# A change to a kernel

A Trainium2 kernel in raw Bass. Each change is traced through the code before it is run; then its result is given, and at the end why.

## The inputs

From the reference program:

~~~python
D_MODEL = 1024
BATCH = 1
SEQ = 128
DEPTH = 2
DEC_BATCH = 1
DEC_SEQ = 512
PAST_LEN = 128
GRID_W = 64
N_BRANCH = 3
BRANCH_W = D_MODEL // 2
HY_ORDER = 2
HY_WIDTH = BRANCH_W
HY_POS_BANDS = 16
HY_POS_DIM = 1 + 2 * HY_POS_BANDS
HY_FILT_HIDDEN = 64
HY_DECAY_TARGET = 1e-2
HY_FAST_DECAY = 0.3
HY_SLOW_DECAY = 1.5
NA_HEADS = 8
NA_HEAD_DIM = BRANCH_W // NA_HEADS
NA_WIN_ROWS = 8
NA_WIN_COLS = 16
DA_HEADS = 8
DA_HEAD_DIM = BRANCH_W // (2 * DA_HEADS)
DA_V_DIM = 2 * DA_HEAD_DIM
D_FF = -(-(8 * D_MODEL) // (3 * 256)) * 256
IN_W = 3 * HY_WIDTH + 3 * BRANCH_W + 3 * BRANCH_W + N_BRANCH * D_MODEL
ROPE_BASE = 10000.0
EPS = 1e-6
Q_BLOCK = 128
NEG_INF = -1e30
kernel_name = 'hybrid_diffusion_trunk_step'
~~~

The reference program's inputs, by name, type and shape:

~~~text
x_prompt: float32 [1, 128, 1024]
x_sample: float32 [1, 512, 1024]
cache_na_k: float32 [1, 2, 128, 8, 64]
cache_na_v: float32 [1, 2, 128, 8, 64]
cache_da_k: float32 [1, 2, 128, 8, 64]
cache_da_v: float32 [1, 2, 128, 8, 64]
c: float32 [1, 1024]
c_ctx: float32 [1024]
w_ada: float32 [2, 1024, 6144]
b_ada: float32 [2, 6144]
norm_mix: float32 [2, 1024]
norm_ffn: float32 [2, 1024]
w_in: float32 [2, 1024, 7680]
hy_conv_w: float32 [2, 3, 1536]
hy_conv_b: float32 [2, 1536]
hy_filt_w1: float32 [2, 33, 64]
hy_filt_b1: float32 [2, 64]
hy_filt_w2: float32 [2, 64, 64]
hy_filt_b2: float32 [2, 64]
hy_filt_w3: float32 [2, 64, 2048]
hy_filt_freq: float32 [2, 64]
hy_bias: float32 [2, 2, 512]
na_rpb: float32 [2, 8, 15, 31]
da_lambda: float32 [2, 4, 32]
da_subln: float32 [2, 64]
w_lift: float32 [2, 3, 512, 1024]
w_out: float32 [2, 1024, 1024]
w_ffn_in: float32 [2, 1024, 5632]
w_ffn_out: float32 [2, 2816, 1024]
norm_final: float32 [1024]
~~~

## The kernel

This version passes the check below. Parts that the changes do not touch are left out, as marked.

~~~python
import math
from contextlib import ExitStack
import numpy as np
import concourse.bass as bass
from concourse import mybir
F32 = mybir.dt.float32
F32R = mybir.dt.float32r
BF16 = mybir.dt.bfloat16
ALU = mybir.AluOpType
ACT = mybir.ActivationFunctionType
AX = mybir.AxisListType.X
DEPTH = 2
D = 1024
KD = D // 128
C = 128
L = 512
T = C + L
HALF = T // 2
NT = T // 128
BW = 512
KB = BW // 128
HEADS = 8
GW = 64
ROWS = L // GW
BLK = 16
DFF = 2816
KF = DFF // 128
KFH = KF // 2
FEAT = 33
HID = 64
EPS = 1e-6
NEG = -1e30
DA_SCALE = 32 ** -0.5
# ... lines 34 to 36 left out
N_FIN, N_FOUT = 2 * KFH, KFH
# ... lines 38 to 46 left out
N_ADA1, N_ADA2 = 3 * KD, 5 * KD
ADA_SLOTS = (2, 3, 4)
# ... lines 49 to 51 left out
HI_ON_ACT = range(S_NA + 1, S_NA + N_NA)
NA_BLOCKS = [[0, 1], [0, 1, 2], [1, 2, 3], [2, 3]]
NA_BIAS0 = [2, 1, 1, 0]
# ... lines 55 to 60 stand in the diff
    ctx = ExitStack()
    with ctx:
        def sem(name):
            return ctx.enter_context(nc.semaphore(name))
        top = [-(-nc.sbuf_base // 32) * 32]
        def keep(name, shape, dt):
            size = int(np.prod(shape[1:])) * (2 if dt == BF16 else 4)
            t = nc.alloc_sbuf_tensor_at(name, list(shape), dt, offset=top[0])
            top[0] += -(-size // 32) * 32
            return t
# ... lines 71 to 77 left out
        ones = keep("ones", [128, 128], F32)
# ... lines 79 to 88 left out
        linvs = keep("linvs", [128, DEPTH, 16], F32)
        mx = keep("mx", [128, 4], F32)
        sums = keep("sums", [128, 2, 40], F32)
        rsum = keep("rsum", [128, 2, 40], F32)
        sum2, rsum2 = (t[:, :, :].rearrange("p a n -> p (a n)") for t in (sums, rsum))
        coef = keep("coef", [128, 4], F32)
        lamt = keep("lamt", [128, 72], F32)
# ... lines 96 to 101 stand in the diff
            off = base + int(round(kib * 1024))
            assert off % 4 == 0 and off + size <= nc.sbuf_usable_end, (name, off + size)
# ... lines 104 to 114 stand in the diff
        isin = at("isin", 88, [128, 4, L // 2])
        cctab = at("cctab", 100, [128, C])
        cstab = at("cstab", 100.5, [128, C])
        csinv = at("csinv", 101, [128, C])
# ... lines 119 to 140 stand in the diff
        zt = at("zt", 101.5, [128, NT, BW])
        yhy_hi = at("yhy_hi", 101.5, [128, KB, T], F32R)
        rawu = [at(f"rawu{i}", 111.5 + 2.625 * i, [128, TW + 2]) for i in range(2)]
        yr = [at(f"yr{i}", 111.5 + 4 * i, [128, 2, BW]) for i in range(NT)]
# ... lines 145 to 185 left out
        PS = ctx.enter_context(nc.psum_tensor("PS", [128, 8, 512], F32))
# ... lines 187 to 190 left out
        def pair(p):
            return PS[:, 2 * p:2 * p + 2, 0:HALF]
        def halves(ap):
            return ap.rearrange("p (h n) -> p h n", h=2)
# ... lines 195 to 198 left out
        s_ones = sem("ones_in")
        s_cin = sem("cond_in")
        s_xin = sem("x_in")
        s_const = sem("consts_in")
        s_fpar = sem("filter_params_in")
        s_fw3 = [sem(f"filter_w3_in{i}") for i in range(DEPTH)]
# ... lines 205 to 208 left out
        s_csig = sem("cond_sigmoid")
        s_cs = sem("cond_silu")
# ... lines 211 to 223 stand in the diff
        s_tab = sem("tables_in")
        ada_in = [[sem(f"ada_in{s}{i}") for i in range(ADA_SLOTS[s])] for s in range(3)]
        ada_used = [sem(f"ada{s}_used") for s in range(3)]
        s_cond = [sem("cond1_in"), sem("cond2_in")]
        s_modr = sem("mod_ready")
        s_sq = sem("squares")
# ... lines 230 to 333 left out
        def blocks_of(ap):
            return ap.rearrange("p (b r c) -> p b r c", b=4, c=BLK)
# ... lines 336 to 348 stand in the diff
                sp.dma_start(dst, src).then_inc(s_const, 16)
            def ada_load(m):
                j = m % ADA_SLOTS[0]
                if m >= ADA_SLOTS[0]:
                    sp.wait_ge(ada_used[0], m - ADA_SLOTS[0] + 1)
                sp.dma_start(ada[0][j][:, :], a["w_ada"][0, m]).then_inc(ada_in[0][j], 16)
            def strip_load(n):
# ... lines 356 to 366 stand in the diff
                strip_load(n)
            for k in (0, 4):
                sp.wait_ge(s_xo, k + 4)
                sp.dma_start(a["y"][:, k:k + 4, 0:HALF], xo[:, k:k + 4, 0:HALF]).then_inc(s_out, 16)
            for k in range(0, KD, 2):
                sp.wait_ge(s_xo, KD + k + 2)
                sp.dma_start(a["y"][:, k:k + 2, HALF:T], xo[:, k:k + 2, HALF:T]).then_inc(s_out, 16)
            sp.wait_ge(s_out, 16 * 6)
        @block.gpsimd
        def _(pool):
            for n in range(DEPTH * STRIPS):
# ... lines 378 to 380 left out
                else:
# ... lines 382 to 390 left out
                    pool.drain()
                nc.gpsimd.tensor_tensor(lo, raw, hi, ALU.subtract).then_inc(w_split, 1)
        @block.tensor
        def _(pe):
# ... lines 395 to 429 left out
            def first_strips(lay, idx, pairs, done, nrm, between):
                n = lay * STRIPS + idx
                order = [(0, u, i - 2 * u) for i in range(KD + 2) for u in range(2) if 0 <= i - 2 * u < KD]
# ... lines 433 to 461 left out
                                    ins.then_inc(w_used, 1)
                ins.then_inc(done, 1)
# ... lines 464 to 470 stand in the diff
                pe.wait_ge(s_rd, 2 * nrm + h + 1)
# ... lines 472 to 547 stand in the diff
            for lay in range(DEPTH):
                first_strips(lay, S_UHY, (3, 0), (s_u, s_u), 2 * lay, (s_spev, 24 * DEPTH) if lay == 0 else None)
# ... lines 550 to 554 left out
                for o in range(2):
                    for i in range(NT):
# ... lines 557 to 564 left out
                        for c in range(KB):
                            src = uhy[:, c, 0:128] if i == 0 else \
# ... lines 567 to 569 left out
                    for fc in range(NT):
                        pe.wait_ge(s_zt, nth(lay, s_zt, 5 * o + (1 if fc == 0 else 5)))
                        if fc >= 2:
                            pe.wait_ge(s_y, nth(lay, s_y, 5 * o + fc - 1))
# ... lines 574 to 833 left out
        def _(act):
            A = nc.scalar.activation
            def norm_square(nrm, i, ready):
                k, cols = (i, slice(0, T)) if i < KD - 1 else (KD - 1, slice((i - 7) * HALF, (i - 6) * HALF))
# ... lines 838 to 844 stand in the diff
                  scale=1.0 / D).then_inc(s_rt, 1)
            def norm_high(nrm, i):
                k, shift = i % KD, 24 * (nrm % 2)
                act.wait_ge(s_t, 16 * nrm + i + 1)
                for sgm, cols in SEGMENTS[i // KD]:
                    ins = A(hhi[:, k, cols], tn[k % 3][:, cols], ACT.Identity, bias=mod[:, shift + k, sgm:sgm + 1])
                ins.then_inc(s_hi, 1)
            def norm_high_all(nrm, x_sem, x0):
                A(early[:, :], wcol[:, W_EPS:W_EPS + 1], ACT.Sqrt)
                for i in range(KD):
                    norm_square(nrm, i, (x_sem, x0 + i + 1))
                norm_root(nrm, 0)
                norm_square(nrm, KD, (x_sem, x0 + KD + 1))
                act.wait_ge(s_modr, nrm + 1)
                for i in range(16):
                    norm_high(nrm, i)
                    if i == 2:
                        norm_root(nrm, 1)
            def ada_load(s, n, lm):
                j = n % ADA_SLOTS[s]
# ... lines 865 to 884 stand in the diff
                u = 2 * lay + o
                g = 12 * u + n
                first = {("A", 0): 0, ("A", 1): 2, ("alt", 0): 1, ("alt", 1): 3}.get((kind, fc), (2 if kind == "A" else 7) + fc)
                first = 12 * u + first
                ps = PS[:, g % 4, :]
                act.wait_ge(s_sp, g + 1)
                def free(e):
                    if e >= N_HST:
                        act.wait_ge(s_spout[e % N_HST], 16 * (e // N_HST))
                if kind == "alt":
                    act.drain()
                    st = hst[first % N_HST]
                    A(st[0:1, :], ps[0:1, :], ACT.Copy, scale=0.5 / (L if fc else C)).then_inc(s_spev, 1)
                    part = 2
                else:
                    part = 0 if kind == "A" else 1
                    w = 1.0 / L
                    if fc < 2:
                        wc = ((W_CA, W_LA), (W_CB, W_LB))[part][fc]
                        w = wcol[:, wc:wc + 1]
                    free(first)
                    st = hst[first % N_HST]
                    ins = A(st[:, :], ps, ACT.Copy, scale=w)
                    if kind == "A" and fc < 2:
                        free(first + 1)
                        ins = A(hst[(first + 1) % N_HST][:, :], ps, ACT.Copy, scale=w)
# ... lines 911 to 934 stand in the diff
            act.wait_ge(s_csd, 16)
            act.wait_ge(s_const, 16 * 8)
            for lay in range(DEPTH):
# ... lines 938 to 940 left out
                for dst, src in ((fcos[:, :, :], a["fcos"]), (fsin[:, :, :], a["fsin"]),
                                 (icos[:, :, :], a["icos"]), (isin[:, :, :], a["isin"]), (cctab[:, :], a["cctab"]),
                                 (cstab[:, :], a["cstab"]), (csinv[:, :], a["csinv"])):
                    act.dma_start(dst, src).then_inc(s_tab, 16)
# ... lines 945 to 948 left out
                for n in range(12):
# ... lines 950 to 959 left out
                    A(g[:, 2:4], p1[:, 64:HALF].rearrange("p (b r c) -> p b r c", b=2, c=BLK),
                      ACT.Copy).then_inc(s_uraw, 1)
                for o in range(2):
# ... lines 963 to 976 left out
                    for c in range(KB):
# ... lines 978 to 981 left out
                        A(ztmp[c % 2][:, 0:T + 1], uhy[:, c, 0:T + 1], ACT.Copy,
                          scale=pars[:, lay, P_HB + 4 * o + c:P_HB + 4 * o + c + 1]).then_inc(s_zb, 1)
# ... lines 984 to 1002 left out
                for n in range(8):
                    strip_hi(lay * STRIPS + S_NA + n + 1)
                    act.wait_ge(s_nq, nth(lay, s_nq, n + 1))
                    dst, sc = (naq, -0.125) if n < 4 else (nak, 1.0)
# ... lines 1007 to 1019 left out
                for n in range(40):
# ... lines 1021 to 1025 left out
                    src = PS[:, n % 4, 0:nk] if qb == 0 else nap[n % 2][:, 0:nk]
# ... lines 1027 to 1070 left out
                def early_sigmoid(e):
# ... lines 1072 to 1074 left out
                    m, cols = r // 2, slice(r % 2 * HALF, (r % 2 + 1) * HALF)
# ... lines 1076 to 1097 left out
                A(ssq[:, :], ssq[:, :], ACT.Sqrt, bias=wcol[:, W_EPS:W_EPS + 1],
                  scale=1.0 / 64).then_inc(s_dsr, 1)
# ... lines 1100 to 1129 left out
                for f in range(2):
                    for j in range(KFH):
# ... lines 1132 to 1135 left out
                        A(halves(silu[j % 2][:, :]), pair(2 * (j % 2)), ACT.Silu).then_inc(s_silu, 1)
                        act.wait_ge(s_gact, nth(lay, s_gact, c + 1))
                        A(ahi[:, j, :], gact[j % 2][:, :], ACT.Copy).then_inc(s_ahi, 1)
# ... lines 1139 to 1150 left out
            norm_root(2 * DEPTH, 1)
        @block.vector
        def _(dve):
# ... lines 1154 to 1159 stand in the diff
                    V.tensor_tensor(ssum[:, :], sq[0][:, :], sq[1][:, :], ALU.add).then_inc(s_ssa, 2)
                else:
                    V.tensor_tensor(ssum[:, cols], ssum[:, cols], sq[k % 2][:, cols], ALU.add).then_inc(s_ssa, 1)
            def norm_recip(nrm, h):
                dve.wait_ge(s_rt, 2 * nrm + h + 1)
                V.reciprocal(rcol[:, h, :], rcol[:, h, :])
                dve.drain()
                if h:
                    dve.wait_ge(s_rs, 2 * nrm + h)
                V.tensor_tensor(rdiag[h][:, :, :], ident[:, :].unsqueeze(1).broadcast_to([128, 3, 128]),
                                rcol[:, h, :].unsqueeze(2).broadcast_to([128, 3, 128]), ALU.mult).then_inc(s_rd, 1)
# ... lines 1171 to 1198 left out
            def ada_dot(s, n, m):
                j = n % ADA_SLOTS[s]
                dve.wait_ge(ada_in[s][j], 16 * (n // ADA_SLOTS[s] + 1))
                for c in range(2):
                    dve.drain()
                    ins = V.tensor_tensor_reduce(adap[s][:, :], ada[s][j][:, :], cond[s][:, c, :], 1.0, 0.0,
                                                 ALU.mult, ALU.add, mraw[:, 2 * m + c:2 * m + c + 1])
                ins.then_inc(ada_used[s], 1)
            def modulation(lay, m0, m1):
                dve.drain()
# ... lines 1209 to 1211 left out
                dve.drain()
            def norm_scale(lay, w):
                g = pars[:, lay, P_NMIX + 8 * w:P_NMIX + 8 * w + 8].unsqueeze(2).broadcast_to([128, KD, 2])
# ... lines 1215 to 1312 stand in the diff
                    dve.drain()
                    lo, hi = uhy[:, c, LAT0:LAT0 + 256], uhy[:, c, LAT0 + 511:LAT0 + 255:-1]
                    V.tensor_tensor(zeo[:, c, 0, :], lo, hi, ALU.add)
                    V.tensor_tensor(zeo[:, c, 1, :], lo, hi, ALU.subtract).then_inc(s_zeo, 1)
                for n in range(12):
# ... lines 1318 to 1321 left out
                    dve.drain()
                    V.scalar_tensor_tensor(u, r[:, 0:T + 1], par[:, P_CW + n:P_CW + n + 1], u, ALU.mult, ALU.add)
                    dve.drain()
                    V.scalar_tensor_tensor(u, r[:, 2:T + 3], par[:, P_CW + 24 + n:P_CW + 25 + n], u,
                                           ALU.mult, ALU.add).then_inc(s_uconv, 1)
                    if n < 4:
                        fold(n)
                for o in range(2):
                    for fc in range(NT):
# ... lines 1331 to 1333 left out
                        dve.drain()
# ... lines 1335 to 1341 left out
                    for c in range(KB):
# ... lines 1343 to 1356 left out
                        dst = uhy[:, c, 0:T + 1] if o == 0 else t[:, 0:T + 1]
# ... lines 1358 to 1368 left out
                for d in range(3):
                    for h in range(HEADS):
                        off = 16 * d
                        src = rpbr[:, h, off:off + 7 * 31 + 16]
# ... lines 1373 to 1601 left out
            for h in range(2):
# ... lines 1603 to 1605 left out
                cols = slice(h * HALF, (h + 1) * HALF)
                for k in range(KD):
                    V.scalar_tensor_tensor(xo[:, k, cols], x[:, k, cols], nfin[:, k:k + 1], pair(2)[:, h, 0:HALF],
                                           ALU.mult, ALU.mult).then_inc(s_xo, 1)
SPECTRA = (("A", 0), ("alt", 0), ("A", 1), ("alt", 1), ("A", 2), ("A", 3), ("A", 4),
           ("B", 0), ("B", 1), ("B", 2), ("B", 3), ("B", 4))
N_A = 7
N_HST = 6
# ... lines 1614 to 1619 stand in the diff
    for bits in (10, 10):
        scale = 2.0 ** (bits - math.ceil(math.log2(rest)))
        part = math.floor(rest * scale) / scale
        parts.append(part)
        rest -= part
    return parts + [float(np.float32(rest))]
TWO_PI = _two_pi_parts()
# ... lines 1627 to 1632 stand in the diff
    n = {}
    n["ident"] = np.eye(128, dtype=f)
    n["ones"] = np.ones((128, 128), f)
    def tables(size):
        k = np.arange(size)
        ang = np.pi * ((k[:, None] * k[None, :]) % (2 * size)) / size
        cos, sin = np.cos(ang).astype(f), np.sin(ang).astype(f)
# ... lines 1640 to 1649 stand in the diff
    for name, m in (("cos", cos), ("sin", sin)):
        n["f" + name] = np.ascontiguousarray(m.reshape(2, 128, L).transpose(1, 0, 2))
        n["i" + name] = np.ascontiguousarray(m.T.reshape(4, 128, L // 2).transpose(1, 0, 2))
    for name, m in zip(("cctab", "cstab", "csinv"), tables(C)):
        n[name] = m
    feats, decays = [], []
    for size in (C, L):
        pos = np.arange(size, dtype=f)
# ... lines 1658 to 1666 stand in the diff
    for col, size in ((W_LA, L), (W_CA, C)):
        wc[:, col] = wc[:, col + 1] = 1.0 / size
        wc[0, col], wc[0, col + 1] = 0.5 / size, 0.0
# ... lines 1670 to 1677 left out
    ang = np.concatenate([(pos // GW).astype(f)[:, None] * inv, (pos % GW).astype(f)[:, None] * inv], axis=-1)
# ... lines 1679 to 1682 left out
    col = lambda b: BLK * b + np.arange(128) % BLK
    mask = np.zeros((128, 10, 128), f)
    for j, blocks in enumerate(NA_BLOCKS):
        cq = col(j)
        c0 = np.clip(cq - BLK // 2, 0, GW - BLK)
# ... lines 1688 to 1694 left out
def kernel(**inputs):
# ... lines 1696 to 1707 left out
    def cols(w, c0, k=KD):
        return w[:, c0:c0 + 128].reshape(k, 128, 128).transpose(1, 0, 2).reshape(128, -1)
    strips, adas = [], []
    for l in range(DEPTH):
# ... lines 1712 to 1723 left out
        for f in range(2):
            for j in range(KFH):
                c0 = 128 * (f * KFH + j)
                strips += [cols(wf, c0), cols(wf, DFF + c0)]
            rows = wg[f * KFH * 128:(f + 1) * KFH * 128].reshape(KFH, 128, KD, 128)
            tiles = rows.transpose(2, 0, 1, 3).reshape(N_FOUT, KD, 128, 128)
# ... lines 1730 to 1736 left out
    n["par"] = np.concatenate([np.concatenate([chunks(g[k][l]) for k in (
        "b_ada", "norm_mix", "norm_ffn", "hy_conv_w", "hy_conv_b", "hy_bias")], axis=1) for l in range(DEPTH)],
        axis=1).reshape(128, DEPTH, P_END)
    n["rep"] = np.concatenate([np.concatenate([
# ... lines 1741 to 1749 stand in the diff
        n[k] = g[k][0].reshape(DEPTH, 128, KB, 128).transpose(0, 3, 2, 1)
    apart = np.zeros((DEPTH, 4, 32, KB, 4, 128), np.float32)
# ... lines 1752 to 1775 left out
    shape = (1, DEPTH, C, HEADS, 64)
    return (y[None, 0:C], ys[None], nak.reshape(shape), nav.reshape(shape), dak.reshape(shape),
            dav.reshape(shape))
~~~

## The check

Each version is built for the chip and then run in the instruction-level simulator with its race detector on. The run must end, and the outputs must be finite and agree with the reference within bounds. A version can fail by a data race, a semaphore race, a deadlock, NaN or inf, wrong values, a read of memory that it has not written, or a refusal by the build. The simulator fills memory that was never written with NaN and refuses most reads of bytes that still belong to an earlier tile.

## Change 1, to the kernel above

~~~diff
--- before.py
+++ after.py
@@ -55,6 +55,8 @@
 MASK0 = [0, 2, 5, 8]
 DA_MAP = 896
 P_BADA, P_NMIX, P_NFFN, P_CW, P_CB, P_HB, P_END = 0, 48, 56, 64, 100, 112, 120
+F_W1, F_W2, F_VEC, F_LAY = 0, 64, 192, 195
+FP_SIGN, FP_TOP, FP_END = 2 * F_LAY, 2 * F_LAY + 1, 2 * F_LAY + 2
 R_SUB, R_LAM, R_LI, R_END = 0, 64, 192, 194
 W_LA, W_LB, W_CA, W_CB, W_EPS, W_M0, W_H0, W_END = 0, 1, 2, 3, 4, 5, 9, 11
 def build(nc, a):
@@ -96,6 +98,7 @@
         ssq = keep("ssq", [128, 40], F32)
         early = keep("early", [128, 1], F32)
         rcol = keep("rcol", [128, 2, 3], F32)
+        fbias = keep("fbias", [128, DEPTH, 2], F32)
         base = top[0]
         def at(name, kib, shape, dt=F32):
             size = int(np.prod(shape[1:])) * (2 if dt == BF16 else 4)
@@ -104,11 +107,12 @@
             return nc.alloc_sbuf_tensor_at(name, list(shape), dt, offset=off)
         hhi = at("hhi", 0, [128, KD, T], F32R)
         hlo = at("hlo", 20, [128, KD, T], F32R)
-        hfull = at("hfull", 0, [128, NT, 4, BW])
-        habs = at("habs", 40, [128, 2, 4, BW])
-        heo = at("heo", 56, [128, NT, 2, BW])
-        ctab = at("ctab", 76, [128, 4, L])
-        stab = at("stab", 84, [128, 4, L])
+        taps = at("taps", 0, [128, 2, 2, 4, BW])
+        tabs = at("tabs", 40, [128, 2, NT, BW])
+        fold4 = at("fold4", 60, [128, 4, 2, BW])
+        ctaps = at("ctaps", 76, [128, 2, 2, BW])
+        ctab = at("ctab", 84, [128, 2, L])
+        stab = at("stab", 88, [128, 2, L])
         fcos = at("fcos", 76, [128, 2, L])
         fsin = at("fsin", 80, [128, 2, L])
         icos = at("icos", 84, [128, 4, L // 2])
@@ -119,22 +123,23 @@
         decay = at("decay", 101, [128, NT, BW])
         hst = [at(f"hst{i}", 111 + 2 * i, [128, BW]) for i in range(N_HST)]
         feats = at("feats", 123, [FEAT, T])
-        farg = [at(f"farg{i}", 125.5 + 2.5 * i, [128, T]) for i in range(DEPTH)]
-        fk = at("fk", 130.5, [HID, T])
-        habst = at("habst", 133, [128, BW])
-        fw3 = at("fw3", 135, [128, 4, BW])
-        fw1 = [at(f"fw1{i}", 143 + 0.625 * i, [FEAT, HID]) for i in range(DEPTH)]
-        fw2 = [at(f"fw2{i}", 143.25 + 0.625 * i, [HID, HID]) for i in range(DEPTH)]
-        fvec = [at(f"fvec{i}", 143.5 + 0.625 * i, [HID, 3]) for i in range(DEPTH)]
-        ada = [[at(f"ada{s}{i}", k + 4 * i, [128, D]) for i in range(ADA_SLOTS[s])]
-               for s, k in enumerate((144.25, 140, 136.5))]
+        farg = at("farg", 125.5, [128, T])
+        fk = at("fk", 128, [128, T])
+        hid = [at(f"hid{i}", 130.5 + 2.5 * i, [128, T]) for i in range(DEPTH)]
+        fw3 = at("fw3", 135.5, [128, 2, 2, BW])
+        wsum = at("wsum", 143.5, [128, 2, BW])
+        fpar = at("fpar", 147.5, [128, FP_END])
+        ada = [[at(f"ada{s}{i}", k + d * i, [128, D]) for i in range(ADA_SLOTS[s])]
+               for s, (k, d) in enumerate(((127, 20.5), (140, 4), (136.5, 4)))]
         cond = [at(f"cond{s}", k, [128, 2, D]) for s, k in enumerate((92, 81, 124.5))]
-        adap = [at(f"adap{s}", k, [128, D]) for s, k in enumerate((130.5, 97, 132.5))]
+        adap = [at(f"adap{s}", k, [128, D]) for s, k in enumerate((123, 97, 132.5))]
         csig = at("csig", 40, [128, 2, D])
-        sq = [at(f"sq{i}", 40 + 2.5 * i, [128, T]) for i in range(2)]
+        sq_first = [at(f"sqf{i}", 135.5 + 2.5 * i, [128, T]) for i in range(2)]
+        ssum_first = at("ssumf", 140.5, [128, T])
+        sq_later = [at(f"sq{i}", 40 + 2.5 * i, [128, T]) for i in range(2)]
         rdiag = [at(f"rdiag{i}", 55 + 1.5 * i, [128, 3, 128]) for i in range(1)] * 2
         tn = [at(f"tn{i}", 47.5 + 2.5 * i, [128, T]) for i in range(3)]
-        ssum = at("ssum", 47.5, [128, T])
+        ssum_later = at("ssum", 47.5, [128, T])
         uhy = at("uhy", 40, [128, 12, TW])
         zeo = at("zeo", 92, [128, KB, 2, L // 2])
         yhy_lo = at("yhy_lo", 40, [128, KB, T], F32R)
@@ -211,13 +216,16 @@
         s_csd = sem("cond_in_dram")
         s_out = sem("outputs_out")
         s_fmm = sem("filter_mlp_sum")
+        s_fev = sem("filter_mlp_kept")
+        s_wts = sem("filter_weights")
+        s_abs = sem("filter_abs")
         s_farg = sem("filter_arg")
         s_fsin = sem("filter_sin")
         s_hmm = sem("filter_sum")
         s_hev = sem("filter_kept")
-        s_l1in = sem("filter_abs")
+        s_l1in = sem("filter_larger")
         s_l1 = sem("filter_l1")
-        s_heo = sem("filter_even_odd")
+        s_fold = sem("filter_folded")
         s_sp = sem("spectrum_sum")
         s_spev = sem("spectrum_kept")
         s_spout = [sem(f"spectrum_out{i}") for i in range(N_HST)]
@@ -336,13 +344,15 @@
         @block.sync
         def _(sp):
             sp.dma_start(feats[:, :], a["feats"]).then_inc(s_feats, 16)
+            sp.dma_start(fpar[:, :], a["fpar"]).then_inc(s_fpar, 16)
+            sp.dma_start(fw3[:, :, :, :], a["fw3"][0]).then_inc(s_fw3[0], 16)
             sp.dma_start(decay[:, :, :], a["decay"]).then_inc(s_decay, 16)
+            sp.dma_start(cond[0][:, :, :], a["cond"]).then_inc(s_cin, 16)
+            sp.dma_start(ones[:, :], a["ones"]).then_inc(s_ones, 16)
             for dst, src in ((ctab[:, :, :], a["ctab"]), (stab[:, :, :], a["stab"]),
                              (cctab[:, :], a["cctab"]), (cstab[:, :], a["cstab"])):
                 sp.dma_start(dst, src).then_inc(s_table, 16)
             sp.dma_start(wcol[:, :], a["wcol"]).then_inc(s_wcol, 16)
-            sp.dma_start(cond[0][:, :, :], a["cond"]).then_inc(s_cin, 16)
-            sp.dma_start(ones[:, :], a["ones"]).then_inc(s_ones, 16)
             for dst, src in ((pars[:, :, :], a["par"]), (reps[:, :, :], a["rep"]), (ident[:, :], a["ident"]),
                              (identb[:, :], a["identb"]), (maskb[:, :, :], a["maskb"]), (ropec[:, :], a["ropec"]),
                              (ropes[:, :], a["ropes"]), (nfin[:, :], a["nfin"])):
@@ -356,11 +366,13 @@
                 if n >= 3:
                     sp.wait_ge(w_used, n - 1)
                 sp.dma_start(wraw[n % 3][:, :, :].rearrange("p k n -> p (k n)"), a["w_strips"][n]).then_inc(w_in[n % 3], 16)
-            for m in range(ADA_SLOTS[0]):
-                ada_load(m)
             sp.dma_start(x[:, :, :], a["x_in"]).then_inc(s_xin, 16)
             for n in range(3):
                 strip_load(n)
+            sp.wait_ge(s_wts, DEPTH)
+            sp.wait_ge(s_fsin, 2 * DEPTH)
+            for m in range(ADA_SLOTS[0]):
+                ada_load(m)
             for m in range(ADA_SLOTS[0], N_ADA1):
                 ada_load(m)
             for n in range(3, DEPTH * STRIPS):
@@ -464,7 +476,7 @@
             def norm_sums(nrm, h):
                 pe.wait_ge(s_ssa, 9 * nrm + 8 + h)
                 for b, c0 in enumerate(BLOCKS):
-                    ins = pe.matmul(pair(2)[:, h, b:b + 1], ssum[:, h * HALF + c0:h * HALF + c0 + 128], ones[:, 0:1],
+                    ins = pe.matmul(pair(2)[:, h, b:b + 1], (ssum_later if nrm else ssum_first)[:, h * HALF + c0:h * HALF + c0 + 128], ones[:, 0:1],
                                     start=True, stop=True)
                 ins.then_inc(s_ss, 1)
             def norm_spread(nrm, h):
@@ -472,76 +484,87 @@
                 for b, c0 in enumerate(BLOCKS):
                     ins = pe.matmul(pair(2)[:, h, c0:c0 + 128], ones[:, :], rdiag[h][:, b, :], start=True, stop=True)
                 ins.then_inc(s_rs, 1)
-            def mlp(lay, n):
-                w, src = (fw1[lay], feats) if n == 0 else (fw2[lay], farg[lay])
+            def mlp(lay, n, p):
+                par = fpar[:, F_LAY * lay:F_LAY * lay + F_LAY]
+                w, src = (par[0:FEAT, F_W1:F_W2], feats[:, :]) if n == 0 else (par[0:HID, F_W2:F_VEC], farg[0:HID, :])
                 if n:
-                    pe.wait_ge(s_fsin, lay + 1)
+                    pe.wait_ge(s_fsin, 2 * lay + 1)
                 for h in range(2):
-                    ins = pe.matmul(PS[0:HID, 2 * lay + h, 0:HALF], w[:, :],
-                                    src[0:w.shape[0], h * HALF:(h + 1) * HALF], start=True, stop=True)
+                    ins = pe.matmul(pair(p)[0:128 if n else HID, h, :], w, src[:, h * HALF:(h + 1) * HALF],
+                                    start=True, stop=True)
                 ins.then_inc(s_fmm, 1)
-            def filter_taps(lay):
-                pe.wait_ge(s_fsin, DEPTH + lay + 1)
-                pe.wait_ge(s_fw3[lay], 16)
-                if lay:
-                    pe.wait_ge(s_heo, 4)
-                    pe.wait_ge(s_l1in, 1)
-                for n in range(4 * NT):
-                    o, i, d = n // 10, n % 10 // 2, n % 2
-                    g = 4 * NT * lay + n
+            def filter_taps(lay, o):
+                pe.wait_ge(s_fsin, 2 * lay + 2)
+                pe.wait_ge(s_fev, 2 * lay + 2)
+                pe.wait_ge(s_wts, lay + 1)
+                for n in range(10):
+                    i, d = TAP_ORDER[n // 2], n % 2
+                    g = 20 * lay + 10 * o + n
                     if g >= 3:
                         pe.wait_ge(s_hev, g - 2)
-                    pe.matmul(PS[:, 4 + g % 3, :], farg[lay][:, i * 128:(i + 1) * 128], fw3[:, 2 * o + d, :],
+                    w = fw3[:, 0, o, :] if d else wsum[:, o, :]
+                    pe.matmul(PS[:, 4 + g % 3, :], hid[lay][:, i * 128:(i + 1) * 128], w,
                               start=True, stop=True).then_inc(s_hmm, 1)
-            def filter_norm(lay):
-                pe.wait_ge(s_l1in, lay + 1)
-                for r in range(2):
-                    for q in range(2):
-                        for c in range(KB):
-                            col = 8 * r + 4 * q + c
-                            for d in range(2):
-                                ins = pe.matmul(PS[:, 7, col:col + 1], habs[:, q, 2 * r + d, c * 128:(c + 1) * 128],
-                                                ones[:, 0:1], start=(d == 0), stop=(d == 1))
+            def filter_norm(lay, o):
+                pe.wait_ge(s_l1in, 2 * lay + o + 1)
+                for seg, tiles in enumerate(((0,), (1, 2, 3, 4))):
+                    for c in range(KB):
+                        col = 16 * lay + 8 * o + 4 * seg + c
+                        for i in tiles:
+                            ins = pe.matmul(PS[:, 7, col:col + 1], tabs[:, 0, i, c * 128:(c + 1) * 128],
+                                            ones[:, 0:1], start=(i == tiles[0]), stop=(i == tiles[-1]))
                 ins.then_inc(s_l1, 1)
             def filter_spectra(lay, o, half):
                 u = 2 * lay + o
-                pe.wait_ge(s_heo, 2 * u + half + 1)
+                pe.wait_ge(s_fold, 2 * u + half + 1)
+                one = ones[0:1, 0:128]
                 for n in (range(N_A, 12) if half else range(N_A)):
                     kind, fc = SPECTRA[n]
                     g = 12 * u + n
                     if g >= 4:
                         pe.wait_ge(s_spev, g - 3)
                     out = PS[:, g % 4, :] if kind != "alt" else PS[0:1, g % 4, :]
-                    tiles = [0] if fc == 0 else [1, 2, 3, 4]
-                    for r, i in enumerate(tiles):
-                        if fc == 0:
-                            w = {"A": cctab[:, :], "B": cstab[:, :], "alt": cstab[:, 0:1]}[kind]
-                        else:
-                            cols = slice((fc - 1) * 128, fc * 128) if kind != "alt" else slice(0, 1)
-                            w = (ctab if kind == "A" else stab)[:, r, cols]
-                        ins = pe.matmul(out, w, heo[:, i, half, :], start=(r == 0), stop=(r == len(tiles) - 1))
+                    if fc == 0:
+                        terms = [({"A": cctab[:, :], "B": cstab[:, :], "alt": cstab[:, 0:1]}[kind], ctaps[:, o, half, :])]
+                    else:
+                        cols = slice((fc - 1) * 128, fc * 128) if kind != "alt" else slice(0, 1)
+                        which = 2 * half + (fc > 2)
+                        terms = [((ctab if kind == "A" else stab)[:, r, cols], fold4[:, which, r, :]) for r in range(2)]
+                        if kind == "A" and fc == 2:
+                            terms.append((one, fold4[0:1, 1, 0, :]))
+                        elif kind == "A" and fc > 2:
+                            terms.append((one, taps[0:1, o, 0, 0, :]))
+                    for r, (w, h) in enumerate(terms):
+                        ins = pe.matmul(out, w, h, start=(r == 0), stop=(r == len(terms) - 1))
                     ins.then_inc(s_sp, 1)
             pe.wait_ge(s_feats, 16)
-            pe.wait_ge(s_fpar, 16 * 3 * DEPTH)
-            mlp(0, 0)
-            mlp(1, 0)
-            mlp(0, 1)
-            mlp(1, 1)
-            filter_taps(0)
+            pe.wait_ge(s_fpar, 16)
+            mlp(0, 0, 3)
+            mlp(0, 1, 3)
+            mlp(1, 0, 1)
+            filter_taps(0, 0)
+            filter_taps(0, 1)
             pe.wait_ge(s_table, 16 * 4)
+            pe.wait_ge(s_ones, 16)
+            pe.wait_ge(s_fev, 3)
             filter_spectra(0, 0, 0)
+            pe.wait_ge(s_hev, 20)
+            mlp(1, 1, 3)
             filter_spectra(0, 0, 1)
-            pe.wait_ge(s_ones, 16)
-            filter_norm(0)
             filter_spectra(0, 1, 0)
-            filter_taps(1)
+            filter_taps(1, 0)
+            filter_norm(0, 0)
             filter_spectra(0, 1, 1)
             filter_spectra(1, 0, 0)
-            filter_norm(1)
+            filter_taps(1, 1)
+            filter_norm(0, 1)
             filter_spectra(1, 0, 1)
+            filter_norm(1, 0)
             filter_spectra(1, 1, 0)
             for h in range(2):
                 norm_sums(0, h)
+            filter_norm(1, 1)
+            for h in range(2):
                 norm_spread(0, h)
             filter_spectra(1, 1, 1)
             pe.wait_ge(s_const, 16 * 8)
@@ -838,7 +861,7 @@
                 act.wait_ge(*ready)
                 if i >= 2:
                     act.wait_ge(s_ssa, 9 * nrm + min(i - 1, 6))
-                A(sq[k % 2][:, cols], x[:, k, cols], ACT.Square).then_inc(s_sq, 1)
+                A((sq_later if nrm else sq_first)[k % 2][:, cols], x[:, k, cols], ACT.Square).then_inc(s_sq, 1)
             def norm_root(nrm, h):
                 act.wait_ge(s_ss, 2 * nrm + h + 1)
                 A(rcol[:, h, :], pair(2)[:, h, 0:3], ACT.Sqrt, bias=wcol[:, W_EPS:W_EPS + 1],
@@ -865,20 +888,45 @@
                 if n >= ADA_SLOTS[s]:
                     act.wait_ge(ada_used[s], n - ADA_SLOTS[s] + 1)
                 act.dma_start(ada[s][j][:, :], a["w_ada"][lm]).then_inc(ada_in[s][j], 16)
+            def mlp_keep(lay, n, p):
+                rows = slice(0, 128 if n else HID)
+                act.wait_ge(s_fmm, 2 * lay + n + 1)
+                if lay or n:
+                    act.wait_ge(s_fsin, 2 * lay + n)
+                A(halves(farg[rows, :]), pair(p)[rows, :, :], ACT.Identity, bias=fbias[rows, lay, n:n + 1],
+                  scale=fpar[rows, F_LAY * lay + F_VEC + 2:F_LAY * lay + F_VEC + 3]).then_inc(s_fev, 1)
+            def mlp_sin(lay, n):
+                act.wait_ge(s_farg, 2 * lay + n + 1)
+                if n == 0:
+                    A(farg[0:HID, :], farg[0:HID, :], ACT.Sin).then_inc(s_fsin, 1)
+                else:
+                    A(hid[lay][0:HID, :], farg[0:HID, :], ACT.Sin)
+                    A(hid[lay][HID:128, 0:256:128], farg[HID:128, 0:256:128], ACT.Sin).then_inc(s_fsin, 1)
+            def taps_abs(lay, o):
+                u = 2 * lay + o
+                act.wait_ge(s_hev, 10 * u + 10)
+                if u:
+                    act.wait_ge(s_l1, u)
+                for d in range(2):
+                    A(tabs[:, d, 0, :], ctaps[:, o, d, :], ACT.Abs)
+                    ins = A(tabs[:, d, 1:NT, :], taps[:, o, d, :, :], ACT.Abs)
+                ins.then_inc(s_abs, 1)
+            act.wait_ge(s_fpar, 16)
             for lay in range(DEPTH):
-                for dst, src in ((fw1[lay][:, :], a["fw1"][lay]), (fw2[lay][:, :], a["fw2"][lay]),
-                                 (fvec[lay][:, :], a["fvec"][lay])):
-                    act.dma_start(dst, src).then_inc(s_fpar, 16)
-            act.dma_start(fw3[0:HID, :, :], a["fw3"][0]).then_inc(s_fw3[0], 16)
-            for n in range(2 * DEPTH):
-                act.wait_ge(s_farg, n + 1)
-                A(farg[n % DEPTH][0:HID, :], farg[n % DEPTH][0:HID, :], ACT.Sin).then_inc(s_fsin, 1)
+                vec = fpar[:, F_LAY * lay + F_VEC:F_LAY * lay + F_VEC + 3]
+                A(fbias[:, lay, :], vec[:, 0:2], ACT.Copy, scale=vec[:, 2:3])
+            act.drain()
+            mlp_keep(0, 0, 3)
+            mlp_sin(0, 0)
+            mlp_keep(0, 1, 3)
+            mlp_sin(0, 1)
+            mlp_keep(1, 0, 1)
             act.wait_ge(s_cin, 16)
             A(csig[:, :, :], cond[0][:, :, :], ACT.Sigmoid).then_inc(s_csig, 1)
             act.wait_ge(s_cs, 1)
             act.dma_start(conds, cond[0][:, :, :]).then_inc(s_csd, 16)
-            act.wait_ge(s_hmm, 4 * NT)
-            act.dma_start(fw3[0:HID, :, :], a["fw3"][1]).then_inc(s_fw3[1], 16)
+            act.wait_ge(s_hmm, 20)
+            act.dma_start(fw3[:, :, :, :], a["fw3"][1]).then_inc(s_fw3[1], 16)
             act.wait_ge(s_wcol, 16)
             def keep_spectrum(lay, o, n):
                 kind, fc = SPECTRA[n]
@@ -911,24 +959,34 @@
                     ins.then_inc(s_spev, 1)
                 act.wait_ge(s_spev, g + 1)
                 act.dma_start(spectra[lay, o, fc, :, part, :], st[:, :]).then_inc(s_spout[first % N_HST], 16)
-            for lay in range(DEPTH):
-                for o in range(2):
-                    for n in range(12):
-                        keep_spectrum(lay, o, n)
-                        if lay == o == 1:
-                            if n < 4:
-                                if n == 0:
-                                    act.wait_ge(s_l1, DEPTH)
-                                for i in range(2 * n, 2 * n + 2 + n // 3):
-                                    norm_square(0, i, (s_xin, 16))
-                            if n == N_A - 1:
-                                norm_root(0, 0)
-                                norm_root(0, 1)
-                            if n == N_A:
-                                act.wait_ge(s_modr, 1)
-                            if n > N_A:
-                                for i in range(4 * (n - N_A) - 4, 4 * (n - N_A)):
-                                    norm_high(0, i)
+            for u in range(2 * DEPTH):
+                for n in range(12):
+                    keep_spectrum(u // 2, u % 2, n)
+                    if u == 0 and n == 4:
+                        mlp_sin(1, 0)
+                    elif u == 0 and n == N_A - 1:
+                        mlp_keep(1, 1, 3)
+                    elif u == 0 and n == 11:
+                        mlp_sin(1, 1)
+                        taps_abs(0, 0)
+                    elif u == 1 and n == N_A - 1:
+                        taps_abs(0, 1)
+                    elif u == 2 and n == N_A - 1:
+                        taps_abs(1, 0)
+                    elif u == 3 and n == 2:
+                        taps_abs(1, 1)
+                    if u == 3 and n < 5:
+                        if n == 0:
+                            act.wait_ge(s_xin, 16)
+                            act.wait_ge(s_hmm, 40)
+                        for i in range(2 * n, min(2 * n + 2, KD + 1)):
+                            norm_square(0, i, (s_xin, 16))
+                    if u == 3 and n == N_A - 1:
+                        norm_root(0, 0)
+                        norm_root(0, 1)
+            act.wait_ge(s_modr, 1)
+            for i in range(2 * KD):
+                norm_high(0, i)
             for i in range(N_HST):
                 act.wait_ge(s_spout[i], 16 * 12 * 2 * DEPTH // N_HST)
             act.wait_ge(s_sp, 24 * DEPTH)
@@ -1154,6 +1212,7 @@
             V = nc.vector
             def add_squares(nrm, i):
                 k, cols = (i, slice(0, T)) if i < KD - 1 else (KD - 1, slice((i - 7) * HALF, (i - 6) * HALF))
+                sq, ssum = (sq_later, ssum_later) if nrm else (sq_first, ssum_first)
                 dve.wait_ge(s_sq, 9 * nrm + i + 1)
                 dve.drain()
                 if k == 1:
@@ -1215,98 +1274,97 @@
                 V.scalar_tensor_tensor(amod[:, w], mod[:, 24 * w + 8:24 * w + 16, :], 1.0, g,
                                        ALU.add, ALU.mult).then_inc(s_modr, 1)
             def filter_arg(lay, n):
-                dve.wait_ge(s_fmm, DEPTH * n + lay + 1)
-                arg = farg[lay][0:HID, :]
-                V.tensor_scalar(halves(arg), PS[0:HID, 2 * lay:2 * lay + 2, 0:HALF], fvec[lay][:, n:n + 1],
-                                fvec[lay][:, 2:3], ALU.add, ALU.mult)
+                dve.wait_ge(s_fev, 2 * lay + n + 1)
+                rows = slice(0, 128 if n else HID)
+                arg, turns = farg[rows, :], fk[rows, :]
+                V.tensor_scalar(turns, arg, 1.0 / (2 * math.pi), MAGIC, ALU.mult, ALU.add)
                 dve.drain()
-                V.tensor_scalar(fk[:, :], arg, 1.0 / (2 * math.pi), MAGIC, ALU.mult, ALU.add)
-                dve.drain()
-                V.tensor_scalar(fk[:, :], fk[:, :], -MAGIC, None, ALU.add)
+                V.tensor_scalar(turns, turns, -MAGIC, None, ALU.add)
                 dve.drain()
                 for c in TWO_PI:
-                    V.scalar_tensor_tensor(arg, fk[:, :], -c, arg, ALU.mult, ALU.add)
+                    V.scalar_tensor_tensor(arg, turns, -c, arg, ALU.mult, ALU.add)
                     dve.drain()
                 V.tensor_scalar(arg, arg, PI_BELOW, -PI_BELOW, ALU.min, ALU.max).then_inc(s_farg, 1)
+            def filter_weights(lay):
+                dve.wait_ge(s_fw3[lay], 16)
+                V.tensor_scalar(fw3[:, 1], fw3[:, 1], fpar[:, FP_SIGN:FP_SIGN + 1], None, ALU.mult)
+                dve.drain()
+                V.scalar_tensor_tensor(wsum[:, :, :], fw3[:, 0], fpar[:, FP_TOP:FP_TOP + 1], fw3[:, 1], ALU.mult, ALU.add)
+                dve.drain()
+                V.scalar_tensor_tensor(fw3[:, 0], fw3[:, 0], fpar[:, FP_SIGN:FP_SIGN + 1], fw3[:, 1],
+                                       ALU.mult, ALU.subtract).then_inc(s_wts, 1)
             def filter_keep(lay, o):
+                if lay:
+                    dve.wait_ge(s_sp, 12 * (o + 1))
+                    dve.wait_ge(s_abs, o + 1)
                 for n in range(10):
-                    i, q = n // 2, 2 * o + n % 2
-                    g = 4 * NT * lay + 10 * o + n
+                    i, d = TAP_ORDER[n // 2], n % 2
+                    g = 20 * lay + 10 * o + n
                     dve.wait_ge(s_hmm, g + 1)
-                    V.tensor_tensor(hfull[:, i, q, :], PS[:, 4 + g % 3, :], decay[:, i, :],
-                                    ALU.mult).then_inc(s_hev, 1)
+                    V.tensor_tensor(taps[:, o, d, i - 1, :] if i else ctaps[:, o, d, :], PS[:, 4 + g % 3, :],
+                                    decay[:, i, :], ALU.mult).then_inc(s_hev, 1)
                 dve.drain()
-                V.memset(hfull[0:1, 0:2, 2 * o + 1, :], 0.0)
-                dve.drain()
-            def even_odd(lay, o, half):
+            def filter_fold(lay, o, half):
                 u = 2 * lay + o
                 if u:
                     dve.wait_ge(s_sp, 12 * (u - 1) + (12 if half else N_A))
-                for i in range(NT):
-                    ins = V.tensor_tensor(heo[:, i, half, :], hfull[:, i, 2 * o, :], hfull[:, i, 2 * o + 1, :],
-                                          ALU.subtract if half else ALU.add)
-                ins.then_inc(s_heo, 1)
-            def filter_abs(lay):
-                if lay:
-                    dve.wait_ge(s_l1, lay)
-                for q, i in ((0, 0), (1, 1)):
-                    V.scalar_tensor_tensor(habs[:, q], hfull[:, i], -1.0, hfull[:, i], ALU.mult, ALU.max)
-                for i in range(2, NT):
-                    for q in range(4):
-                        dve.drain()
-                        V.scalar_tensor_tensor(habst[:, :], hfull[:, i, q], -1.0, hfull[:, i, q], ALU.mult, ALU.max)
-                        dve.drain()
-                        ins = V.tensor_tensor(habs[:, 1, q], habst[:, :], habs[:, 1, q], ALU.add)
-                ins.then_inc(s_l1in, 1)
-                dve.drain()
+                near, far = taps[:, o, half, 0:2, :], taps[:, o, half, 2:4, :]
+                for i, op in ((0, ALU.subtract if half else ALU.add), (1, ALU.add if half else ALU.subtract)):
+                    ins = V.tensor_tensor(fold4[:, 2 * half + i], near, far, op)
+                ins.then_inc(s_fold, 1)
+            def filter_larger(lay, o):
+                dve.wait_ge(s_abs, 2 * lay + o + 1)
+                V.tensor_tensor(tabs[:, 0], tabs[:, 0], tabs[:, 1], ALU.max).then_inc(s_l1in, 1)
             def filter_linv(lay):
-                dve.wait_ge(s_l1, lay + 1)
-                V.reciprocal(linvs[:, lay], PS[:, 7, 0:16])
+                dve.wait_ge(s_l1, 2 * lay + 2)
+                V.reciprocal(linvs[:, lay], PS[:, 7, 16 * lay:16 * lay + 16])
+            def dots(m0, m1):
+                for m in range(m0, m1):
+                    ada_dot(0, m, m)
             for lay in range(DEPTH):
-                V.memset(farg[lay][HID:128, :], 0.0)
-            V.memset(fw3[HID:128, :, :], 0.0)
-            dve.wait_ge(s_fpar, 16 * 3 * DEPTH)
-            for n in range(2):
-                for lay in range(DEPTH):
-                    filter_arg(lay, n)
+                V.memset(hid[lay][HID:128, :], 0.0)
+            filter_arg(0, 0)
+            dve.wait_ge(s_fpar, 16)
+            filter_weights(0)
+            filter_arg(0, 1)
             dve.wait_ge(s_csig, 1)
             V.tensor_tensor(cond[0][:, :, :], cond[0][:, :, :], csig[:, :, :], ALU.mult).then_inc(s_cs, 1)
             dve.wait_ge(s_decay, 16)
             filter_keep(0, 0)
-            even_odd(0, 0, 0)
+            filter_fold(0, 0, 0)
             filter_keep(0, 1)
-            even_odd(0, 0, 1)
-            dve.wait_ge(s_cs, 1)
-            filter_abs(0)
-            even_odd(0, 1, 0)
-            for m in range(0, 4):
-                ada_dot(0, m, m)
-            even_odd(0, 1, 1)
-            for m in range(4, 13):
-                ada_dot(0, m, m)
-            filter_linv(0)
+            filter_fold(0, 0, 1)
+            filter_arg(1, 0)
+            filter_fold(0, 1, 0)
+            filter_arg(1, 1)
+            filter_weights(1)
+            filter_larger(0, 0)
+            filter_fold(0, 1, 1)
+            dots(0, 3)
             filter_keep(1, 0)
-            even_odd(1, 0, 0)
+            filter_larger(0, 1)
+            filter_fold(1, 0, 0)
+            dots(3, 9)
             filter_keep(1, 1)
-            filter_abs(1)
-            even_odd(1, 0, 1)
-            for m in range(13, 16):
-                ada_dot(0, m, m)
-            even_odd(1, 1, 0)
-            for m in range(16, N_ADA1):
-                ada_dot(0, m, m)
+            filter_fold(1, 0, 1)
+            filter_larger(1, 0)
+            filter_fold(1, 1, 0)
+            dots(9, 12)
+            filter_larger(1, 1)
+            filter_fold(1, 1, 1)
+            for k in range(1, KD + 1):
+                add_squares(0, k)
             dve.wait_ge(s_const, 16 * 8)
+            for h in range(2):
+                norm_recip(0, h)
+            dots(12, N_ADA1)
             modulation(0, 0, N_ADA1)
             norm_scale(0, 0)
-            even_odd(1, 1, 1)
-            for k in range(1, KD + 1):
-                add_squares(0, k)
-            filter_linv(1)
+            for lay in range(DEPTH):
+                filter_linv(lay)
             for lay in range(DEPTH):
                 par, linv, rep = pars[:, lay], linvs[:, lay], reps[:, lay]
                 if lay == 0:
-                    for h in range(2):
-                        norm_recip(0, h)
                     for h in range(2):
                         norm_apply(0, h)
                 def fold(c):
@@ -1614,6 +1672,7 @@
 Z_BANK, CTX_BANK = (6, 4), 5
 BLOCKS = (0, 128, 192)
 SEGMENTS = (((0, slice(0, C)), (1, slice(C, HALF))), ((1, slice(HALF, T)),))
+TAP_ORDER = (1, 3, 2, 4, 0)
 MAGIC = 1.5 * 2.0 ** 23
 def _two_pi_parts():
     rest, parts = 2 * math.pi, []
@@ -1627,6 +1686,7 @@
 PI_BELOW = float(np.nextafter(np.float32(math.pi), np.float32(0)))
 def grid_rows(src):
     return bass.AP(src.tensor, src.offset, [list(src.ap[0]), [31, ROWS], [1, BLK]])
+MIRRORED = np.concatenate([np.arange(L // 2), [L // 2], np.arange(L - 1, L // 2, -1)])
 TOKENS = np.arange(L).reshape(ROWS, 4, BLK).transpose(1, 0, 2).reshape(-1)
 def constants():
     f = np.float32
@@ -1640,10 +1700,15 @@
         fwd, inv = sin.copy(), sin.copy()
         fwd[:, 0] = inv[0, :] = 1 - 2 * (k % 2)
         return cos, fwd, inv
-    freqs = np.concatenate([np.arange(0, L, 2), np.arange(1, L, 2)])
-    for name, m in zip(("ctab", "stab"), tables(L)):
-        n[name] = np.ascontiguousarray(m[:, freqs].reshape(4, 128, L).transpose(1, 0, 2))
+    freqs = np.concatenate([np.arange(0, L, 4), np.arange(2, L, 4), np.arange(1, L, 2)])
     half = np.arange(L // 2)
+    ang = np.pi * (half[:, None] * freqs[None, :] % (2 * L)) / L
+    cos, sin = np.cos(ang).astype(f), np.sin(ang).astype(f)
+    cos[0, C:] = 0.0
+    sin[0] = np.sin(np.pi * (freqs % 4) / 2).astype(f) * (freqs % 2)
+    sin[:, 0] = 1 - 2 * (half % 2)
+    for name, m in (("ctab", cos), ("stab", sin)):
+        n[name] = np.ascontiguousarray(m.reshape(2, 128, L).transpose(1, 0, 2))
     ang = np.pi * ((2 * half[:, None] + 1) * freqs[None, :] % (4 * L)) / (2 * L)
     cos, sin = np.cos(ang).astype(f), np.sin(ang).astype(f)
     sin[:, 0] = 1 - 2 * (half % 2)
@@ -1658,9 +1723,10 @@
         t = pos / f(size)
         bands = np.linspace(1e-4, 15, 16).astype(f)
         ang = f(2 * math.pi / size) * pos[:, None] * bands[None, :]
-        feats.append(np.concatenate([t[:, None], np.cos(ang), -np.sin(ang)], axis=-1).astype(f))
+        order = np.arange(C) if size == C else MIRRORED
+        feats.append(np.concatenate([t[:, None], np.cos(ang), -np.sin(ang)], axis=-1).astype(f)[order])
         deltas = np.linspace(math.log(1e-2) / 1.5, math.log(1e-2) / 0.3, BW).astype(f)
-        decays.append(np.exp(-t[:, None] * np.abs(deltas)[None, :]).astype(f))
+        decays.append(np.exp(-t[:, None] * np.abs(deltas)[None, :]).astype(f)[order])
     n["feats"] = np.ascontiguousarray(np.concatenate(feats).T)
     n["decay"] = np.ascontiguousarray(np.concatenate(decays).reshape(NT, 128, BW).transpose(1, 0, 2))
     wc = np.zeros((128, W_END), f)
@@ -1741,9 +1807,16 @@
         np.broadcast_to(v.reshape(1, -1), (128, v.size)) for v in (
             g["da_subln"][l], g["da_lambda"][l], np.array([li[l], 1 - li[l]], np.float32))], axis=1)
         for l in range(DEPTH)], axis=1).reshape(128, DEPTH, R_END)
-    n["fw1"], n["fw2"] = g["hy_filt_w1"], g["hy_filt_w2"]
-    n["fw3"] = g["hy_filt_w3"].reshape(DEPTH, HID, 4, BW)
-    n["fvec"] = np.stack([g["hy_filt_b1"], g["hy_filt_b2"], g["hy_filt_freq"]], -1)
+    fpar = np.zeros((128, FP_END), np.float32)
+    for l in range(DEPTH):
+        fpar[0:FEAT, F_LAY * l + F_W1:F_LAY * l + F_W2] = g["hy_filt_w1"][l]
+        fpar[0:HID, F_LAY * l + F_W2:F_LAY * l + F_VEC] = np.tile(g["hy_filt_w2"][l], (1, 2))
+        for i, k in enumerate(("b1", "b2", "freq")):
+            fpar[:, F_LAY * l + F_VEC + i] = np.tile(g["hy_filt_" + k][l], 2)
+    fpar[:, FP_SIGN] = np.where(np.arange(128) < HID, 1.0, -1.0)
+    fpar[:, FP_TOP] = np.arange(128) < HID
+    n["fpar"] = fpar
+    n["fw3"] = np.tile(g["hy_filt_w3"].reshape(DEPTH, HID, 2, 2, BW).transpose(0, 1, 3, 2, 4), (1, 2, 1, 1, 1))
     for k in ("cache_na_v", "cache_da_v"):
         n[k] = g[k][0].reshape(DEPTH, 128, BW)
     for k in ("cache_na_k", "cache_da_k"):
~~~

### Trace

1. Hunks in order.
- Constants: F_LAY=195, FP_END=392. `fbias` is added to the kept buffers.
- SBUF map: `taps` 0–32 KiB, `tabs` 40–60, `fold4` 60–76, `ctaps` 76–84, `ctab`/`stab` 84–92, `farg` 125.5, `fk` 128, `hid` 130.5–135.5, `fw3` 135.5–143.5, `wsum` 143.5–147.5, `fpar` from 147.5; `ada[0]` slots at 127 and 147.5, `adap[0]` at 123; `sq_first`/`ssum_first` lie over `fw3`.
- Semaphores: s_fev, s_wts, s_abs, s_fold are added; s_l1in now counts to 4.
- Sync queue: ada loads are moved behind s_wts and s_fsin.
- PE: mlp, taps, norm, spectra are rewritten and reordered.
- ACT: mlp_keep, mlp_sin, taps_abs and a new u/n loop.
- DVE: weights, folds, larger, a new order.
- Host: MIRRORED, freqs, fpar, fw3.

2. Overlays. Does ada slot 0 (127–131) hit live data? It covers the ends of `farg`, `fk` and the first 0.5 KiB of `hid[0]`. The load sits behind `sp.wait_ge(s_fsin, 2 * DEPTH)`. That value comes from mlp_sin(1,1), after mlp(1,1,3), which waits for s_hev 20 and so for all layer-0 tap matmuls. Slot 1 (147.5–151.5) covers `fpar`, whose last readers are mlp_keep(1,1) and filter_weights(1), behind s_fsin 4 and s_wts 2. `adap[0]` is written only after those loads. Closed.

3. `fw3` is reloaded after `act.wait_ge(s_hmm, 20)`, and `sq_first` over it is written after s_hmm 40, the last tap matmul. `csig` (40–56) under `tabs` is covered by ACT's wait on s_cs before any taps_abs. Both hold.

4. PSUM. mlp(0,*) uses banks 6 and 7; taps use 4, 5, 6 after s_fev 2. mlp(1,0,1) uses banks 2 and 3, released by `pe.wait_ge(s_fev, 3)` before spectra. mlp(1,1,3) follows s_hev 20, so bank 6 is empty; filter_taps(1,0) waits s_fev 4 before filter_norm writes bank 7. No shared bank is left unordered.

5. Operands and first writes. The lower half of `hid` gets a memset, then a strided Sin into columns 0 and 128. `fbias` is followed by `act.drain()`. `one` is ones[0:1, 0:128] with K=1, and s_ones is awaited. All operands have writers before first reads.

6. Arithmetic. The weights give top rows f+b and bottom rows -b for `wsum`; the difference has f-b and -(f-b). Bottom hid rows are nonzero only at position 0, so the sum is f there and the difference is 0. max(|f+b|, |f-b|) equals |f|+|b|, the L1 term. For the fold, near j pairs with far L-j; even f takes near+far under cosine, odd f near-far, and sine takes the opposite, as `which = 2 * half + (fc > 2)` selects. Row 0 pairs positions 0 and 256: cosine 1 for f≡0 mod 4, t0-t256 for f≡2 (the fold4[0:1, 1, 0] term), t0 for odd f (the taps term). The sine row is ±1 at odd f. Values agree.

7. Order of the first half. DVE: fold(0,0,1), filter_arg(1,0), needing s_fev 3, which ACT gives before its loop. ACT mlp_sin(1,0) follows n=4 and releases mlp(1,1); mlp_keep(1,1) follows n=6; mlp_sin(1,1) follows n=11, released by filter_arg(1,1) on s_fev 4. taps_abs(0,0) gives s_abs 1 for filter_larger(0,0). Each wait has its producer earlier.

8. Middle. taps_abs(0,1) at u=1, n=6 waits s_l1 1, from filter_norm(0,0), after filter_taps(1,0), which needs filter_keep(1,0) on DVE: s_sp 12 and s_abs 1 are there. taps_abs(1,0) at u=2, n=6 waits s_l1 2 from filter_norm(0,1), after filter_taps(1,1), which needs filter_keep(1,1) with s_sp 24 and s_abs 2. filter_larger(1,0) then gets s_abs 3. This part runs through.

9. Last unit, u=3. DVE runs filter_fold(1,1,0), dots(9,12), filter_larger(1,1), filter_fold(1,1,1), and only then `for k in range(1, KD + 1): add_squares(0, k)`. filter_larger(1,1) begins with `dve.wait_ge(s_abs, 2 * lay + o + 1)`, so 4. s_abs is raised once per taps_abs: (0,0), (0,1), (1,0) give 3, and 4 needs taps_abs(1,1).

10. ACT at u=3. At n=0: keep_spectrum, wait s_xin and s_hmm 40, then norm_square for i=0 and 1; those have no s_ssa wait. At n=1: keep_spectrum, then `range(2 * n, min(2 * n + 2, KD + 1))` gives i=2 and 3. In norm_square, `if i >= 2: act.wait_ge(s_ssa, 9 * nrm + min(i - 1, 6))` asks s_ssa 1 for i=2. At n=2, later on the same queue, stands `elif u == 3 and n == 2: taps_abs(1, 1)`.

11. Can s_ssa reach 1 beforehand? It rises in add_squares, whose k=1 call makes it 2. For norm 0 that loop is behind filter_larger(1,1) in DVE's program order. So ACT at n=1 waits for add_squares(0,1); DVE waits at filter_larger(1,1) for s_abs 4; s_abs 4 waits for ACT to reach n=2. The Trainium skill makes both queues strict FIFO, so neither can step past its wait. The cycle has no timing in it.

12. PE cannot break it: norm_sums(0,0) needs s_ssa 8, and spectra(1,1,0) stops on s_spev once ACT stands still. Nothing on PE raises s_ssa or s_abs.

13. Weighing. No race, unwritten read or illegal operand appeared in the printed lines, and the folded arithmetic is sound. The cycle in steps 9–11 is certain on every schedule, while the rest closed. The forecast is that the version halts in the last spectrum unit, ACT on s_ssa and DVE on s_abs.

Verdict before the run: it deadlocks (chance of passing: 3 in 100).

### Result

The version deadlocked.

~~~text
DeadlockException: Deadlock detected!
simulate(): machine quiescent with 45 timeline(s) still parked — deadlock:
  core 0 I-20284: parked on SemWait { wait: SyncWait { sync_type: semaphore, id: 157, ant_name: Some("squares_added"), wait_mode: sem_ge_imm, wait_value: Some(1), wait_reg: None }, receive_overhead_ns: 8 }
  core 0 I-22818: parked on SemWait { wait: SyncWait { sync_type: semaphore, id: 124, ant_name: Some("filter_abs"), wait_mode: sem_ge_imm, wait_value: Some(4), wait_reg: None }, receive_overhead_ns: 7 }
  core 0 I-255: parked on SemWait { wait: SyncWait { sync_type: semaphore, id: 150, ant_name: Some("ada0_used"), wait_mode: sem_ge_imm, wait_value: Some(13), wait_reg: None }, receive_overhead_ns: 0 }
  core 0 I-2592: parked on SemWait { wait: SyncWait { sync_type: semaphore, id: 133, ant_name: Some("spectrum_kept"), wait_mode: sem_ge_imm, wait_value: Some(39), wait_reg: None }, receive_overhead_ns: 29 }
[cut]
~~~

## Trying a fix

Steps 9 to 11 found this. The message matches: `squares_added` 1 is ACT in norm_square for i=2, `filter_abs` 4 is DVE in filter_larger(1, 1). `ada0_used` 13 and `spectrum_kept` 39 are SP and PE stalled behind them. The repair can raise the fourth s_abs before that square.

~~~diff
--- before.py
+++ after.py
@@ -974,5 +974,5 @@
                     elif u == 2 and n == N_A - 1:
                         taps_abs(1, 0)
-                    elif u == 3 and n == 2:
+                    elif u == 3 and n == 0:
                         taps_abs(1, 1)
                     if u == 3 and n < 5:
~~~

taps_abs(1, 1) then stands ahead of every norm_square. Its waits are s_hev 40 and s_l1 3, and filter_norm(1, 0) precedes the spectrum that ACT has just kept at n=0, so neither closes a new cycle. s_abs 4 frees DVE for add_squares, and `tabs` is already read. The remaining risk is a fault hidden after this point, in the overlays of the norm, the PSUM banks or the values; the printed orders there close. Chance of passing: 84 in 100.

The patched version failed with a data race.

~~~text
RaceCondition: Single-core race (core 0)
READ(amod_69) without proper synchronization with prior op WRITE(amod_69) which is DVE instruction #203, but this READ is only synchronized with DVE instructions through #202.
Prior Instruction I-22919 : DVE TensorScalarPtr out=[dt.float32@amod_69_set:[[32, 128], [1, 16]]] in=[dt.float32@mod_68_set+16:[[96, 128], [1, 16]], 1, dt.float32@pars_65_set+48:[[240, 128], [1, 8], [0, 2]]] op0=AluOpType.add reverse0=False op1=AluOpType.mult reverse1=False apply_transpose=False is_tensor_scalar_addr=False is_scalar_tensor_tensor=True is_tensor_tensor_scan=False negate_second_output=False  update:S[mod_ready]++1
[cut]
~~~

### A second try, on top of the first

The deadlock is gone, and a race that it hid now shows. I-22919 is the DVE scalar_tensor_tensor of norm_scale(0, 0): it writes `amod` and raises `mod_ready`. The message, cut before it describes the reader, calls the write DVE instruction #203 and the READ synchronized only through #202. The next printed DVE work is filter_linv, two reciprocals, then norm_apply(0, h), whose left-out body likely reads `amod`. Before the change, the drains in add_squares and norm_recip stood between the write and norm_apply. The change moved both ahead of norm_scale, and its waits on s_l1 concern PE only. The repair must complete DVE's own writes before norm_apply. A drain after the filter_linv loop covers `amod` and also `linvs`, whose write lost the same drain of norm_recip.

~~~diff
--- before.py
+++ after.py
@@ -1363,4 +1363,5 @@
             for lay in range(DEPTH):
                 filter_linv(lay)
+            dve.drain()
             for lay in range(DEPTH):
                 par, linv, rep = pars[:, lay], linvs[:, lay], reps[:, lay]
~~~

The drain stands after the write of `amod` and after both reciprocals, and before every norm_apply, so the same-engine reads find completed writes, as they did in the passing kernel. A drain waits only for DVE's earlier instructions, so it adds no cycle and moves no semaphore count. The remaining risk lies later: an overlay of `tn`, `hhi` or the strips on the filter buffers, or wrong values, none of which a run has reached. Chance of passing: 83 in 100.

The patched version passed the check.

The run confirms both patches together; a pass does not prove the drain for `linvs`, and no chip ran the patched version. They cure the cycle and the race. ACT's squares now wait behind `taps_abs(1, 1)`, and `norm_apply` behind both reciprocals; change 1 stays whole. The squares could instead start after n = 2. The first try's "the printed orders there close" is false: the `amod` order was open. That `norm_apply` reads `amod` was a guess at left-out lines.

## Why change 1 failed

Two faults stood in the version. The cycle is settled by program order in the code together with the Trainium skill's strict FIFO for ACT and DVE: an increment cannot help when it stands behind a wait that needs the other queue to move on. Before the change, the absolute values were DVE's own work and ACT only waited for `s_l1`, so DVE reached `add_squares(0, 1)` without waiting for a step that ACT takes only after its third square. By the FIFO rule a chip would hang too; not run.

The second rule is that program order on DVE does not by itself make a read after a write safe. The Trainium skill's page on VectorE says that the pipeline flush after each operation is no data fence, and the race detector asks for a drain or a wait. The lines that lie after `norm_scale` had such drains until change 1 reordered them. Whether a chip would return stale `amod` here, with other DVE instructions in between, is not shown.

The trace in hindsight. The forecast of a deadlock was right, and steps 9 to 11 decided it. Step 12 also holds: the parked wait for 39 is `g - 3` at g = 42, the last spectrum of `filter_spectra(1, 1, 0)`. Step 3 has one wrong number: `csig` is [128, 2, 1024] of 4 bytes, so it covers 40–48 KiB and not 40–56; it still lies under `tabs`, and the conclusion stands. Step 13 says "No race" in the printed lines and "the rest closed". The second run contradicts this: the diff shows `norm_recip` and the squares moved ahead of `norm_scale`, and no drain left between the write of `amod` and `norm_apply`. The trace listed DVE's new order but did not follow the drains that moved with it. The patched version passed, so nothing else in the change failed the check.

To carry over. When work is interleaved into another engine's loop at chosen trip numbers, write both strict-FIFO queues side by side and check that each wait's increment does not stand behind a wait that the first queue satisfies only later. When calls are reordered on one engine, also check which drains moved with them.
